# A change to a kernel

A Trainium2 kernel in raw Bass. Each change is traced through the code before it is run; then its result is given, and at the end why.

## The inputs

From the reference program:

~~~python
D_MODEL = 1024
BATCH = 1
SEQ = 512
DEPTH = 1
HEAD_DIM = 64
A_Q_HEADS = 6
A_KV_HEADS = 2
A_GROUPS = A_Q_HEADS // A_KV_HEADS
B_Q_HEADS = 6
B_KV_HEADS = 2
B_GROUPS = B_Q_HEADS // B_KV_HEADS
M_HEADS = 4
N_MEM = 256
GRID_W = 64
Q_BLOCK = 128
WINDOW = 128
ROPE_THETA = 10000.0
N_BRANCHES = 3
N_EXPERTS = 32
TOP_K = 4
D_EXPERT = D_MODEL
SWIGLU_ALPHA = 1.702
SWIGLU_LIMIT = 7.0
MOE_BLOCK = 128
EPS = 1e-6
A_Q = A_Q_HEADS * HEAD_DIM
A_KV = A_KV_HEADS * HEAD_DIM
B_Q = B_Q_HEADS * HEAD_DIM
B_KV = B_KV_HEADS * HEAD_DIM
M_Q = M_HEADS * HEAD_DIM
GATE_W = N_BRANCHES * D_MODEL
IN_WIDTH = A_Q + 2 * A_KV + B_Q + 2 * B_KV + M_Q + GATE_W
kernel_name = "hybrid_gated_gqa_window_memory_moe_encoder"
_drawn_inputs = setup_inputs
def setup_inputs(seed: int = 0) -> dict:
    key = jax.random.key(seed)
    ks = jax.random.split(key, 24)
    f32 = jnp.float32
    w = lambda k, shape, fan_in: jax.random.normal(k, shape, f32) * fan_in ** -0.5
    gain = lambda k, shape: 1.0 + 0.02 * jax.random.normal(k, shape, f32)
    small = lambda k, shape, sc: sc * jax.random.normal(k, shape, f32)
    L = DEPTH
    return {
        "x": jax.random.normal(ks[0], (BATCH, SEQ, D_MODEL), f32),
        "mem": jax.random.normal(ks[1], (BATCH, N_MEM, D_MODEL), f32),
        "norm_mix": gain(ks[2], (L, D_MODEL)),
        "w_in": w(ks[3], (L, D_MODEL, IN_WIDTH), D_MODEL),
        "q_norm_a": gain(ks[4], (L, HEAD_DIM)),
        "k_norm_a": gain(ks[5], (L, HEAD_DIM)),
        "sink_b": small(ks[6], (L, B_Q_HEADS), 0.5),
        "norm_mem": gain(ks[7], (L, D_MODEL)),
        "w_mem_kv": w(ks[8], (L, D_MODEL, 2 * M_Q), D_MODEL),
        "w_branch_a": w(ks[9], (L, A_Q, D_MODEL), A_Q),
        "w_branch_b": w(ks[10], (L, B_Q, D_MODEL), B_Q),
        "w_branch_m": w(ks[11], (L, M_Q, D_MODEL), M_Q),
        "w_out": w(ks[12], (L, D_MODEL, D_MODEL), D_MODEL),
        "norm_ffn": gain(ks[13], (L, D_MODEL)),
        "w_router": w(ks[14], (L, D_MODEL, N_EXPERTS), D_MODEL),
        "b_router": small(ks[15], (L, N_EXPERTS), 0.01),
        "w_gate_up": w(ks[16], (L, N_EXPERTS, D_MODEL, 2 * D_EXPERT), D_MODEL),
        "b_gate_up": small(ks[17], (L, N_EXPERTS, 2 * D_EXPERT), 0.02),
        "w_down": w(ks[18], (L, N_EXPERTS, D_EXPERT, D_MODEL), D_EXPERT),
        "b_down": small(ks[19], (L, N_EXPERTS, D_MODEL), 0.02),
        "norm_final": gain(ks[20], (D_MODEL,)),
    }
def setup_inputs(seed=0):
    import zlib
    import numpy as np
    out = dict(_drawn_inputs(seed))
    spreads = {}
    factors = {'norm_mix': 3.018,
     'q_norm_a': 6.422,
     'k_norm_a': 7.023,
     'sink_b': 61.576,
     'norm_mem': 5.471,
     'b_gate_up': 18.361,
     'b_down': 21.312,
     'norm_final': 8.678,
     'norm_ffn': 4.428,
     'b_router': 6.634}
    for name, (base, spread) in spreads.items():
        noise = np.random.default_rng([zlib.crc32(name.encode()), seed]).standard_normal(out[name].shape)
        drawn = base * np.exp(spread * noise) if base else spread * noise
        out[name] = __import__('jax').numpy.asarray(drawn.astype(out[name].dtype))
    for name, factor in factors.items():
        out[name] = (out[name] * factor).astype(out[name].dtype)
    return out
~~~

## The kernel

This version passes the check below. Parts that the changes do not touch are left out, as marked.

~~~python
from contextlib import ExitStack
import numpy as np
import concourse.bass as bass
from concourse import mybir
ALU = mybir.AluOpType
ACT = mybir.ActivationFunctionType
AX_X = mybir.AxisListType.X
F32 = mybir.dt.float32
F32R = mybir.dt.float32r
BF16 = mybir.dt.bfloat16
I32 = mybir.dt.int32
U32 = mybir.dt.uint32
P = 128
D = 1024
SEQ = 512
TB = SEQ // P
KD = D // P
N_MEM = 256
MB = N_MEM // P
HD = 64
N_Q = 6
GROUPS = 3
M_HEADS = 4
GRID_W = 64
EPS = 1e-6
SCALE = HD ** -0.5
MASKED = -1e30
N_EXP = 32
TOP_K = 4
ALPHA = 1.702
LIMIT = 7.0
SLOTS = 96
MAX_JOBS = (SEQ * TOP_K + N_EXP * (SLOTS - 1)) // SLOTS + 1
MOST_BLOCKS = -(-SEQ // SLOTS)
MIN_PAIRS = SEQ * TOP_K // SLOTS // 2
NJ = MAX_JOBS + MAX_JOBS % 2 + 1
QA, KA, VA = 0, 384, 512
QB, KB, VB = 640, 1024, 1152
QM, GATES = 1280, 1536
COLS = 512
UNIT = KD * COLS
W_ROPE = 4 * TB * HD
def constants():
    pos = np.arange(SEQ, dtype=np.int32)
    def cos_sin(p, d):
        inv = np.float32(10000.0) ** (-np.arange(0, d, 2, dtype=np.float32) / np.float32(d))
        ang = p.astype(np.float32)[:, None] * inv[None, :].astype(np.float32)
        c, s = np.cos(ang), np.sin(ang)
        return np.concatenate([c, c], 1), np.concatenate([-s, s], 1)
# ... lines 50 to 56 left out
    for t in range(TB):
        cols[:, t] = t * P + p
    cols[:, 4] = SEQ + p
    cols[:, 5] = -(SEQ + p)
    cols[:, 6] = p
    cols[:, 7] = 1.0
    before = (p[:, None] < p[None, :]).astype(np.float32)
# ... lines 64 to 69 left out
    def __init__(self, eng, sem, start=0):
        self.eng, self.sem, self.n = eng, sem, start
    def inc(self, ins):
        ins.then_inc(self.sem, 1)
        self.n += 1
    def link(self, ins):
        self.inc(ins)
        self.eng.wait_ge(self.sem, self.n)
def encoder_kernel(nc, x, mem, norm_mix, w_in, q_norm_a, k_norm_a, sink_b, norm_mem, w_mem_kv,
# ... lines 79 to 81 left out
    with ctx:
        KIB = 1024
        base = -(-nc.sbuf_base // 32) * 32
        ctx.enter_context(nc.sbuf_tensor("whole_sbuf", [P, (nc.sbuf_usable_end - base - 64) // 4], F32))
        def sb(name, shape, dt, at):
            return nc.alloc_sbuf_tensor_at(name, shape, dt, offset=base + at)
        def sem(name):
            return ctx.enter_context(nc.semaphore(name))
# ... lines 90 to 98 left out
        probs = sb("probs", [P, TB, COLS], F32, 120 * KIB)
        y_hi = sb("y_hi", [P, KD, SEQ], F32R, 96 * KIB)
        y_lo = sb("y_lo", [P, KD, SEQ], F32R, 112 * KIB)
        h_hi = sb("h_hi", [P, KD, SEQ], F32R, 128 * KIB)
        h_lo = sb("h_lo", [P, KD, SEQ], F32R, 144 * KIB)
        mem_hi = sb("mem_hi", [P, KD, N_MEM], F32R, 160 * KIB)
        mem_lo = sb("mem_lo", [P, KD, N_MEM], F32R, 168 * KIB)
        y_t = sb("y_t", [P, KD, SEQ], F32, 160 * KIB)
        kv_mem = sb("kv_mem", [P, MB, COLS], F32, 166 * KIB)
        merged = sb("merged", [P, TB, D], F32, 160 * KIB)
        h2 = sb("h2", [P, TB, D], F32, 160 * KIB)
        bias_f = sb("bias_f", [96, 3 * D], F32, 176 * KIB)
        q_t = sb("q_t", [P, N_Q, SEQ], F32, 176 * KIB)
        k_t = sb("k_t", [P, SEQ], F32, 188 * KIB)
        probs_t = sb("probs_t", [P, TB, SEQ], F32, 190 * KIB)
        rope_sb = sb("rope_sb", [P, 2, TB, HD], F32, 190 * KIB)
        rope_cos = sb("rope_cos", [P, 512], F32, 194 * KIB)
# ... lines 116 to 125 left out
        def small(name, shape, dt):
            nonlocal at
            t = sb(name, shape, dt, at)
            size = int(np.prod(shape[1:])) * (2 if dt == BF16 else 4)
            at += -(-size // 32) * 32
            return t
# ... lines 132 to 159 left out
        before = small("before", [P, P], F32)
# ... lines 161 to 181 left out
        zeros_e = small("zeros_e", [P, N_EXP], F32)
        assert at <= 128 * KIB
        place_t = sb("place_t", [N_EXP, TB, P], F32, 128 * KIB)
        gate_t = sb("gate_t", [N_EXP, TB, P], F32, 130 * KIB)
        logits_t = sb("logits_t", [N_EXP, TB, P], F32, 132 * KIB)
        xt_hi = sb("xt_hi", [P, KD, SLOTS], F32R, 160 * KIB)
        xt_lo = sb("xt_lo", [P, KD, SLOTS], F32R, 164 * KIB)
        xg = [sb(f"xg{i}", [SLOTS, D], F32, (168 + 4 * i) * KIB) for i in range(2)]
        at_hi = sb("at_hi", [P, KD, SLOTS], F32R, 176 * KIB)
        at_lo = sb("at_lo", [P, KD, SLOTS], F32R, 180 * KIB)
        g_sb = sb("g_sb", [SLOTS, COLS], F32, 184 * KIB)
        sg_sb = sb("sg_sb", [SLOTS, COLS], F32, 186 * KIB)
        act_sb = sb("act_sb", [SLOTS, COLS], F32, 188 * KIB)
        y_sb = sb("y_sb", [SLOTS, D], F32, 190 * KIB)
        slot_hot = sb("slot_hot", [P, TB, SLOTS], F32, 194 * KIB)
        at = 196 * KIB
        place_job = small("place_job", [P, TB, NJ], F32)
        gate_job = small("gate_job", [P, TB, NJ], F32)
        job_hot_b = small("job_hot_b", [96, NJ], BF16)
        expert_b = small("expert_b", [96, 2, SLOTS], BF16)
        slot_rhs = small("slot_rhs", [P, TB, 4], F32)
        slot_miss = small("slot_miss", [SLOTS, 2], F32)
        slot_row = small("slot_row", [SLOTS, 2], I32)
        no_row = small("no_row", [SLOTS, 1], I32)
        sum_row = small("sum_row", [SLOTS, 2], I32)
        slot_gate = small("slot_gate", [SLOTS, 2], F32)
        job_table = small("job_table", [1, 2, 64], I32)
        table_end = small("table_end", [1, 1], F32)
        mark_sb = small("mark_sb", [1, 1], F32)
        assert at <= 200 * KIB
        xf = sb("xf", [P, TB, D], F32, 96 * KIB)
        final_gain = sb("final_gain", [P, D], F32, 112 * KIB)
        final_stat = sb("final_stat", [P, 4, TB], F32, 206 * KIB + 1824)
        f_ss, f_ms, f_rt, f_rstd = (final_stat[:, n, :] for n in range(4))
        ps = ctx.enter_context(nc.psum_tensor("ps", [P, 8, 512], F32))
        h2_rows = nc.dram_tensor("h2_rows", (SEQ + SLOTS, D), F32).ap()
        x_rows = nc.dram_tensor("x_rows", (SEQ + SLOTS, D), F32).ap()
        x_in = [sem(f"x_in{t}") for t in range(TB)]
        mem_in = sem("mem_in")
        const_in = sem("const_in")
        gains_in = sem("gains_in")
        ident_in = sem("ident_in")
        rope_in = sem("rope_in")
        rope_b_in = sem("rope_b_in")
        band_in = sem("band_in")
        bias_in = sem("bias_in")
        raw_in = [sem(f"raw_in{i}") for i in range(2)]
        first_in = sem("first_in")
        part_in = [sem(f"part_in{i}") for i in range(8)]
        x2_in = sem("x2_in")
        router_in = sem("router_in")
        ones_ready = sem("ones_ready")
        pool_chain = sem("pool_chain")
        dve_chain = sem("dve_chain")
        sq_done = sem("sq_done")
        ms_ready = sem("ms_ready")
        rt_ready = sem("rt_ready")
        tr_ps_gain = sem("tr_ps_gain")
        gains_ready = sem("gains_ready")
        rstd_ready = sem("rstd_ready")
        tr_ps = sem("tr_ps")
        h_hi_done = sem("h_hi_done")
        h_lo_done = sem("h_lo_done")
        wh_done = sem("wh_done")
        wl_done = sem("wl_done")
        gemm_ps = sem("gemm_ps")
        proj_done = sem("proj_done")
        rope_done = sem("rope_done")
        band_ready = sem("band_ready")
        q_zero = sem("q_zero")
        qk_ps = sem("qk_ps")
        qk_low = sem("qk_low")
        qk_high = sem("qk_high")
        score_ps = sem("score_ps")
        max_ready = sem("max_ready")
        exp_done = sem("exp_done")
        sink_done = sem("sink_done")
        probs_ready = sem("probs_ready")
        pt_ps = sem("pt_ps")
        pt_done = sem("pt_done")
        y_ps = sem("y_ps")
        y_done = sem("y_done")
        y_hi_done = sem("y_hi_done")
        y_lo_done = sem("y_lo_done")
        gate_done = sem("gate_done")
        gated_done = sem("gated_done")
        merge_done = sem("merge_done")
        mt_ps = sem("mt_ps")
        m_hi_done = sem("m_hi_done")
        m_lo_done = sem("m_lo_done")
        x2_done = sem("x2_done")
        sq2_done = sem("sq2_done")
        ms2_ready = sem("ms2_ready")
        rt2_ready = sem("rt2_ready")
        h2_done = sem("h2_done")
        h2t_ps = sem("h2t_ps")
        h2t_a = sem("h2t_a")
        h2t_d = sem("h2t_d")
        lt_ps = sem("lt_ps")
        lt_sb = sem("lt_sb")
        lg_ps = sem("lg_ps")
        rows_out = sem("rows_out")
        top_ready = sem("top_ready")
        top_exp = sem("top_exp")
        chosen_ready = sem("chosen_ready")
        place_ps = sem("place_ps")
        blocks_ready = sem("blocks_ready")
        blocks_ps = sem("blocks_ps")
        hot_ready = sem("hot_ready")
        hot_ps = sem("hot_ps")
        place_ready = sem("place_ready")
        placet_ps = sem("placet_ps")
        placet_ready = sem("placet_ready")
        jobs_ps = sem("jobs_ps")
        table_ready = sem("table_ready")
        slot_hot_ready = sem("slot_hot_ready")
        slot_ps = sem("slot_ps")
        slot_ready = sem("slot_ready")
        moe_chain = sem("moe_chain")
        xg_in = [sem(f"xg_in{i}") for i in range(2)]
        xt_ps = sem("xt_ps")
        xt_hi_done = sem("xt_hi_done")
        xt_lo_done = sem("xt_lo_done")
        g_ready = sem("g_ready")
        sg_ready = sem("sg_ready")
        act_clamped = sem("act_clamped")
        act_ready = sem("act_ready")
        at_ps = sem("at_ps")
        at_hi_done = sem("at_hi_done")
        at_lo_done = sem("at_lo_done")
        y_ready = sem("y_ready")
        added = sem("added")
        marked = sem("marked")
        rows_kept = sem("rows_kept")
        xf_in = [sem(f"xf_in{t}") for t in range(TB)]
        fgain_in = sem("fgain_in")
        fsq_done = sem("fsq_done")
        fms_ready = sem("fms_ready")
        frt_ready = sem("frt_ready")
        out_ready = sem("out_ready")
        out_done = sem("out_done")
        w_in_k = w_in[0].rearrange("(k p) n -> p k n", p=P)
        w_kv_k = w_mem_kv[0].rearrange("(k p) n -> p k n", p=P)
        w_out_k = w_out[0].rearrange("(k p) n -> p k n", p=P)
        def kview(t, k, n):
            return t[:, 0:k * n].rearrange("p (k n) -> p k n", k=k)
        def unit_parts(u):
            r = kview(raw[u % 2], KD, COLS)
            if u < 3:
                return [(r, w_in_k[:, :, u * COLS:(u + 1) * COLS])]
            if u == 3:
                return [(r, w_kv_k)]
            if u >= 16:
                return [(r, w_out_k[:, :, (u - 16) * COLS:(u - 15) * COLS])]
            half, branch = (u - 4) // 2 // 3, (u - 4) // 2 % 3
            if u % 2 == 0:
                c = GATES + branch * D + half * COLS
                return [(r, w_in_k[:, :, c:c + COLS])]
            n = slice(half * COLS, (half + 1) * COLS)
            if branch == 2:
                return [(r[:, 0:2, :], w_branch_m[0].rearrange("(k p) n -> p k n", p=P)[:, :, n])]
            w = (w_branch_a, w_branch_b)[branch][0].rearrange("(g j d) n -> g d j n", g=2, d=HD)
            return [(r[HD * g:HD * (g + 1), 0:GROUPS, :], w[g][:, :, n]) for g in range(2)]
        UNITS = 18
        BANK = [0 if u == 3 else 4 * (u % 2) for u in range(18)]
        UNIT_K = [KD] * 4 + [KD, 3, KD, 3, KD, 2] * 2 + [KD, KD]
        UNIT_TB = [TB, TB, TB, MB] + [TB] * 14
        GEMMS = [0]
        for n in UNIT_TB:
            GEMMS.append(GEMMS[-1] + n)
        RAW_BASE, loads = [], [0, 0]
        for u in range(UNITS):
            loads[u % 2] += 16 * len(unit_parts(u))
            RAW_BASE.append(loads[u % 2])
        def halves(u):
            mid = (UNIT_K[u] + 1) // 2
            return ((0, mid), (mid, UNIT_K[u]))
        def split_high(act, u):
            if u >= 2:
                act.wait_ge(gemm_ps, GEMMS[u - 1])
            for a, b in halves(u):
                act.wait_ge(*((first_in, 16) if u == a == 0 else (raw_in[u % 2], RAW_BASE[u])))
                nc.scalar.activation(wh[u % 2][:, a * COLS:b * COLS], raw[u % 2][:, a * COLS:b * COLS],
                                     ACT.Copy).then_inc(wh_done, 1)
        def split_low(dve, u, parts=(0, 1)):
            for n in parts:
                a, b = halves(u)[n]
                dve.wait_ge(wh_done, 2 * u + n + 1)
                nc.vector.tensor_tensor(wl[u % 2][:, a * COLS:b * COLS], raw[u % 2][:, a * COLS:b * COLS],
                                        wh[u % 2][:, a * COLS:b * COLS].bitcast(F32), ALU.subtract).then_inc(wl_done, 1)
        HEADS = [("a", GROUPS * g + j, g, j) for g in range(2) for j in range(GROUPS)]
        HEADS += [("m", m // 2 + GROUPS * (m % 2), m % 2, 6 + m // 2) for m in range(M_HEADS)]
        HEADS += [("b", GROUPS * g + j, g, GROUPS + j) for g in range(2) for j in range(GROUPS)]
        NH = len(HEADS)
        FIRST = {n: "amb".index(HEADS[n][0]) for n in range(NH) if n == 0 or HEADS[n][0] != HEADS[n - 1][0]}
        FIRST_B = M_HEADS + N_Q
        WIDTH = {"m": N_MEM, "a": SEQ, "b": 3 * P}
        PAIRS = (GROUPS, M_HEADS // 2, GROUPS)
        PREP_BANKS = [0, 4, 7, 11]
        PREP_LOW = [0, 4, 7, 11]
        PREP_HIGH = [0, 3, 5, 8]
        def window(qb):
            lo, hi = max(qb - 1, 0), min(qb + 2, TB)
            return lo, hi, lo - (qb - 1)
        wgu = w_gate_up[0].rearrange("e (k p) n -> e p k n", p=P)
        wdn = w_down[0].rearrange("e (k p) n -> e p k n", p=P)
        PARTS, HALF = 12, UNIT // 2
        RAW_SLOTS, SPLIT_SLOTS = 8, 6
        LEAD = 4
        def expert_part(e, p):
            c, f = p // 2, p % 2
            if c < 4:
                n = (c % 2) * D + (c // 2) * COLS
                return wgu[e, :, 4 * f:4 * f + 4, n:n + COLS]
            k = 4 * (c - 4) + 2 * f
            return wdn[e, :, k:k + 2, :]
        def half_of(ring, m, slots):
            m = m % slots
            return ring[m // 2][:, (m % 2) * HALF:(m % 2 + 1) * HALF]
        def raw_part(m):
            t = half_of(raw, m, RAW_SLOTS)
            return t.rearrange("p (k n) -> p k n", n=COLS if m % PARTS < 8 else D)
        W1, G1 = 2 * UNITS, GEMMS[UNITS]
        def wait_low(eng, i, m):
            eng.wait_ge(wl_done, i * (2 * PARTS) + (W1 + m + 1))
        def wait_raw(eng, i, m):
            eng.wait_ge(part_in[m % RAW_SLOTS], i * 48 + 16 * (m // RAW_SLOTS + 1))
        CHAIN, FIRST_CHAIN = 3, 1
        block = ctx.enter_context(nc.Block())
        @block.sync
        def _(sp):
            sp.dma_start(ident[:], fixed[:, 0:P]).then_inc(ident_in, 16)
            for t in range(TB):
                sp.dma_start(x_sb[:, t, :], x[0, t * P:(t + 1) * P, :]).then_inc(x_in[t], 16)
            def load_unit(u):
                if u >= 2:
                    sp.wait_ge(wl_done, 2 * (u - 1))
                for dst, src in unit_parts(u):
                    sp.dma_start(dst, src).then_inc(raw_in[u % 2], 16)
            mid = KD // 2
            sp.dma_start(kview(raw[0], KD, COLS)[:, 0:mid, :], w_in_k[:, 0:mid, 0:COLS]).then_inc(first_in, 16)
# ... lines 423 to 448 left out
            for m in range(4):
                sp.wait_ge(wl_done, 2 * (UNITS - 1 + m // 2))
                sp.dma_start(raw_part(m), expert_part(0, m)).then_inc(part_in[m], 16)
            sp.dma_start(h2_rows[SEQ:SEQ + SLOTS, :], x[0, 0:SLOTS, :]).then_inc(rows_out, 16)
            sp.wait_ge(wl_done, 2 * UNITS + 1)
            sp.dma_start(raw_part(8), expert_part(0, 8)).then_inc(part_in[0], 16)
# ... lines 455 to 459 left out
            def load_part(e, i, m):
                if m >= RAW_SLOTS:
                    wait_low(sp, i, m - RAW_SLOTS)
                sp.dma_start(raw_part(m), expert_part(e, m % PARTS)).then_inc(part_in[m % RAW_SLOTS], 16)
            sp.wait_ge(table_ready, 1)
            for m in range(9, RAW_SLOTS + LEAD):
                load_part(0, 0, m)
            sp.wait_ge(xg_in[0], 16)
            for m in (6, 7):
                load_part(0, 0, m)
# ... lines 470 to 473 left out
            with sp.Fori(0, pairs_but_one) as i:
                for b in range(2):
                    e = sp.value_load(job_table[0:1, 0, bass.ds(i * 2 + b + 2, 1)], min_val=0, max_val=N_EXP - 1)
                    for p in range(PARTS):
                        load_part(e, i, 2 * PARTS + b * PARTS + p)
# ... lines 479 to 490 left out
        def _(act):
# ... lines 492 to 510 left out
            def take_mem():
                for q in range(KD // 2):
                    act.wait_ge(tr_ps, KD + q + 1)
                    for k in (2 * q, 2 * q + 1):
                        ins = nc.scalar.activation(mem_hi[:, k, :], ps[:, 4 + q, (k % 2) * N_MEM:(k % 2 + 1) * N_MEM], ACT.Identity,
                                                   scale=gains[:, KD + k:KD + k + 1])
                    ins.then_inc(h_hi_done, 1)
            def take_proj(u, pieces, row=0):
                for t in range(UNIT_TB[u]):
                    if u == 0 and t == 2:
                        take_mem()
                    act.wait_ge(gemm_ps, GEMMS[u] + t + 1)
                    for dst, a, b in pieces(t):
                        src, n = ps[:, BANK[u] + t, a:b], b - a
                        if n == N_Q * HD:
                            dst = dst.rearrange("p (j g d) -> p g j d", g=2, d=HD)
                            src = src.rearrange("p (g j d) -> p g j d", g=2, d=HD)
                        ins = nc.scalar.activation(dst, src, ACT.Copy, scale=row_rstd[:, row + t:row + t + 1])
                    ins.then_inc(proj_done, 1)
# ... lines 530 to 537 left out
            def prepare(b):
                for j in range(PAIRS[b]):
                    act.wait_ge(qk_ps, PREP_BANKS[b] + j + 1)
                    nc.scalar.activation(q_t[0:HD, j, :], ps[0:HD, 4 + j, :], ACT.Copy).then_inc(qk_low, 1)
                act.wait_ge(qk_ps, PREP_BANKS[b + 1])
                nc.scalar.activation(k_t[:], ps[:, 4 + PAIRS[b], :], ACT.Copy).then_inc(qk_low, 1)
# ... lines 544 to 557 left out
            def take_probs_t(n):
                kind = HEADS[n][0]
                if n:
                    act.wait_ge(y_ps, n)
                for qb in range(TB):
                    act.wait_ge(pt_ps, TB * n + qb + 1)
                    lo, hi = window(qb)[:2] if kind == "b" else (0, WIDTH[kind] // P)
                    nc.scalar.activation(probs_t[:, lo:hi, qb * P:(qb + 1) * P],
                                         ps[:, 4 + qb % 2, 0:(hi - lo) * P].rearrange("p (c q) -> p c q", q=P),
                                         ACT.Copy).then_inc(pt_done, 1)
            def take_y(n):
                half, chunk = HEADS[n][2:]
                act.wait_ge(y_ps, n + 1)
                nc.scalar.activation(y_t[HD * half:HD * (half + 1), chunk, :], ps[HD * half:HD * (half + 1), 6 + n % 2, :],
                                     ACT.Copy).then_inc(y_done, 1)
# ... lines 573 to 589 left out
                if n == 1:
                    split_high(act, 5)
            act.wait_ge(y_done, NH)
            nc.scalar.activation(y_hi[:], y_t[:], ACT.Copy).then_inc(y_hi_done, 1)
            def take_merged(ks):
                for k in ks:
                    act.wait_ge(mt_ps, k + 1)
                    nc.scalar.activation(h_hi[:, k, :], ps[:, k, :], ACT.Copy).then_inc(m_hi_done, 1)
            for i in range(6):
                g = 4 + 2 * i
                for t in range(TB):
                    act.wait_ge(gemm_ps, GEMMS[g] + t + 1)
                    if i:
                        act.wait_ge(gated_done, TB * (i - 1) + t + 1)
                    nc.scalar.activation(gate_sb[:, t, :], ps[:, t, :], ACT.Sigmoid, scale=row_rstd[:, t:t + 1]).then_inc(gate_done, 1)
                if i == 5:
                    take_merged(range(KD // 2))
                split_high(act, g + 2)
                split_high(act, g + 3)
            take_merged(range(KD // 2, KD))
            def moe_high(i, m):
                wait_raw(act, i, m)
                if m >= SPLIT_SLOTS or not isinstance(i, int):
                    act.wait_ge(gemm_ps, i * (2 * PARTS) + (G1 + m - SPLIT_SLOTS + 1))
                nc.scalar.activation(half_of(wh, m, SPLIT_SLOTS), half_of(raw, m, RAW_SLOTS), ACT.Copy).then_inc(wh_done, 1)
            def square(t):
                act.wait_ge(x2_done, TB + t + 1)
                if t:
                    act.wait_ge(sq2_done, t)
                nc.scalar.activation(ps[:, 2:4, :], x2[:, t, :].rearrange("p (a n) -> p a n", a=2), ACT.Square,
                                     accum_out=row_ss[:, t:t + 1]).then_inc(sq2_done, 1)
                act.wait_ge(ms2_ready, t + 1)
                nc.scalar.activation(row_rt[:, t:t + 1], row_ms[:, t:t + 1], ACT.Sqrt).then_inc(rt2_ready, 1)
            def take_h2(t):
                act.wait_ge(h2t_ps, t + 1)
                if t:
                    act.wait_ge(lt_ps, t)
                nc.scalar.activation(h2_t[:, 0:4, :], ps[:, 0, :].rearrange("p (k m) -> p k m", k=4),
                                     ACT.Copy).then_inc(h2t_a, 1)
            act.wait_ge(gemm_ps, GEMMS[17])
            for m in range(2):
                moe_high(0, m)
            for t in range(TB):
                square(t)
                if t == TB - 1:
                    act.wait_ge(gemm_ps, GEMMS[UNITS])
                    moe_high(0, 2)
                if t:
                    take_h2(t - 1)
            for m in range(3, LEAD):
                moe_high(0, m)
            take_h2(TB - 1)
            for t in range(TB):
                act.wait_ge(top_ready, t + 1)
                nc.scalar.activation(top_e[:, t, :], top_v[:, t, 0:TOP_K], ACT.Exp, bias=top_neg[:, t:t + 1],
                                     accum_out=top_sum[:, t:t + 1]).then_inc(top_exp, 1)
            def take_xt(n, h):
                act.wait_ge(xt_ps, n * 2 + h + 1)
                nc.scalar.activation(xt_hi[:, 4 * h:4 * h + 4, :], ps[:, 7 - h, 0:4 * SLOTS].rearrange("p (k m) -> p k m", k=4),
                                     ACT.Copy).then_inc(xt_hi_done, 1)
            act.wait_ge(table_ready, 1)
            take_xt(0, 0)
            take_xt(0, 1)
            n_pairs = act.value_load(job_table[0:1, 1, 0:1], min_val=MIN_PAIRS, max_val=NJ // 2)
            with act.Fori(0, n_pairs) as i:
                for b in range(2):
                    j = i * 2 + b
                    def take_act(h):
                        act.wait_ge(at_ps, j * 2 + h + 1)
                        nc.scalar.activation(at_hi[:, 4 * h:4 * h + 4, :], ps[:, 7 - h, 0:4 * SLOTS].rearrange("p (k m) -> p k m", k=4),
                                             ACT.Copy).then_inc(at_hi_done, 1)
                    for p in range(PARTS):
                        if p == 6 or p == 10:
                            take_act(p // 10)
                        moe_high(i, b * PARTS + p + LEAD)
                        if p == 2 or p == 6:
                            act.wait_ge(g_ready, j * 2 + p // 6 + 1)
                            nc.scalar.activation(sg_sb[:], g_sb[:], ACT.Sigmoid, scale=ALPHA).then_inc(sg_ready, 1)
                        if p >= 10:
                            take_xt(j + 1, p - 10)
                    act.wait_ge(gemm_ps, j * PARTS + (G1 + PARTS))
                    act.wait_ge(added, j * 16 + 16)
                    act.wait_ge(slot_ready, j + 1)
                    for n in range(2):
                        nc.scalar.activation(y_sb[:, n * COLS:(n + 1) * COLS], ps[0:SLOTS, 4 + n, :], ACT.Copy,
                                             scale=slot_gate[:, b:b + 1]).then_inc(y_ready, 1)
            for t in range(TB):
                act.wait_ge(xf_in[t], 16)
                nc.scalar.activation(ps[:, 2 * t:2 * t + 2, :], xf[:, t, :].rearrange("p (a n) -> p a n", a=2), ACT.Square,
                                     accum_out=f_ss[:, t:t + 1]).then_inc(fsq_done, 1)
                act.wait_ge(fms_ready, t + 1)
                nc.scalar.activation(f_rt[:, t:t + 1], f_ms[:, t:t + 1], ACT.Sqrt).then_inc(frt_ready, 1)
        @block.gpsimd
        def _(pool):
            step = Tally(pool, pool_chain)
            pool.dma_start(band[:, 0:2, :], fixed[:, 3 * P + 8:5 * P + 8].rearrange("p (a n) -> p a n", a=2)).then_inc(band_in, 16)
            pool.dma_start(ident_b[:], fixed[:, 0:P]).then_inc(band_in, 16)
            nc.gpsimd.memset(ones[:], 1.0)
            nc.gpsimd.memset(band[:, 2, :], MASKED).then_inc(ones_ready, 1)
            for g in range(3):
                rows = slice(N_EXP * g, N_EXP * (g + 1))
                pool.dma_start(bias_f[rows, 0:2 * D], b_gate_up[0]).then_inc(bias_in, 16)
                pool.dma_start(bias_f[rows, 2 * D:3 * D], b_down[0]).then_inc(bias_in, 16)
            pool.wait_ge(bias_in, 96)
            def to_parts(rows):
                step.inc(nc.gpsimd.tensor_copy(bias_gu[rows, :], bias_f[rows, 0:2 * D]))
                step.link(nc.gpsimd.tensor_copy(bias_down[rows, :], bias_f[rows, 2 * D:3 * D]))
            def take_off(rows):
                step.inc(nc.gpsimd.tensor_tensor(bias_f[rows, 0:2 * D], bias_f[rows, 0:2 * D], bias_gu[rows, :], ALU.subtract))
                step.link(nc.gpsimd.tensor_tensor(bias_f[rows, 2 * D:3 * D], bias_f[rows, 2 * D:3 * D], bias_down[rows, :],
                                                  ALU.subtract))
            to_parts(slice(0, 96))
            for lo in (32, 64):
                take_off(slice(lo, lo + 32))
                to_parts(slice(lo, lo + 32))
            take_off(slice(64, 96))
            to_parts(slice(64, 96))
            nc.gpsimd.memset(q_t[:], 0.0).then_inc(q_zero, 1)
            def gather(n, s):
                nc.gpsimd.indirect_dma_start(out=xg[s][:], out_offset=None, in_=h2_rows,
                                             in_offset=bass.IndirectOffsetOnAxis(ap=slot_row[:, s:s + 1], axis=0)).then_inc(xg_in[s], 16)
            def mark(marks):
                pool.wait_ge(marked, marks + 2)
                nc.gpsimd.tensor_tensor(mark_sb[:], ones[0:1, 0:1], ones[0:1, 0:1], ALU.mult).then_inc(marked, 1)
            pool.dma_start(x_rows[SEQ:SEQ + SLOTS, :], x[0, 0:SLOTS, :]).then_inc(added, 16)
            pool.wait_ge(rows_out, 16 * (1 + 2 * TB))
            nc.gpsimd.memset(mark_sb[:], 0.0).then_inc(marked, 1)
            nc.gpsimd.memset(no_row[:], 0).then_inc(marked, 1)
            nc.gpsimd.memset(sum_row[:], 0).then_inc(rows_kept, 1)
            pool.wait_ge(slot_ready, 1)
            gather(0, 0)
            n_pairs = pool.value_load(job_table[0:1, 1, 0:1], min_val=MIN_PAIRS, max_val=NJ // 2)
            pool.wait_ge(marked, 2)
            with pool.Fori(0, n_pairs) as i:
                for b in range(2):
                    j = i * 2 + b
                    pool.wait_ge(rows_kept, j + 1)
                    nc.gpsimd.tensor_tensor(sum_row[:, b:b + 1], slot_row[:, b:b + 1], no_row[:], ALU.add).then_inc(rows_kept, 1)
                    pool.wait_ge(slot_ready, j + 2)
                    mark(j * 2)
                    gather(j + 1, 1 - b)
                    pool.wait_ge(y_ready, j * 2 + 2)
                    pool.wait_ge(added, j * 16 + 16)
                    pool.wait_ge(rows_kept, j + 2)
                    mark(j * 2 + 1)
                    nc.gpsimd.indirect_dma_start(out=x_rows, out_offset=bass.IndirectOffsetOnAxis(ap=sum_row[:, b:b + 1], axis=0),
                                                 in_=y_sb[:], in_offset=None, compute_op=ALU.add).then_inc(added, 16)
            pool.wait_ge(added, n_pairs * 32 + 16)
            for s in range(2):
                pool.wait_ge(xg_in[s], n_pairs * 16 + 16 * (1 - s))
        @block.vector
        def _(dve):
            step = Tally(dve, dve_chain)
            dve.wait_ge(tr_ps_gain, 1)
            nc.vector.tensor_copy(gains[:], ps[:, 0, 0:2 * KD]).then_inc(gains_ready, 1)
            dve.wait_ge(gains_ready, 1)
            for k in range(KD):
                dve.wait_ge(h_hi_done, k + 1)
                nc.vector.scalar_tensor_tensor(out=h_lo[:, k, :], in0=ps[:, k, :], scalar=gains[:, k:k + 1],
                                               in1=h_hi[:, k, :].bitcast(F32), op0=ALU.mult, op1=ALU.subtract).then_inc(h_lo_done, 1)
            split_low(dve, 0)
            split_low(dve, 1)
            dve.wait_ge(sq_done, TB + MB)
            nc.vector.tensor_scalar(row_ms[:, 0:6], row_ss[:, 0:6], 1.0 / D, EPS, ALU.mult, ALU.add).then_inc(ms_ready, 1)
            dve.wait_ge(rt_ready, 1)
            nc.vector.reciprocal(row_rstd[:, 0:6], row_rt[:, 0:6]).then_inc(rstd_ready, 1)
            for q in range(KD // 2):
                dve.wait_ge(h_hi_done, KD + q + 1)
                for k in (2 * q, 2 * q + 1):
                    ins = nc.vector.scalar_tensor_tensor(out=mem_lo[:, k, :], in0=ps[:, 4 + q, (k % 2) * N_MEM:(k % 2 + 1) * N_MEM],
                                                         scalar=gains[:, KD + k:KD + k + 1], in1=mem_hi[:, k, :].bitcast(F32),
                                                         op0=ALU.mult, op1=ALU.subtract)
                ins.then_inc(h_lo_done, 1)
            split_low(dve, 2)
            dve.wait_ge(rope_in, 16 * 10)
            dve.wait_ge(proj_done, TB)
            step.link(nc.vector.tensor_tensor(squares[:], proj[:, :, 0:COLS], proj[:, :, 0:COLS], ALU.mult))
            step.link(nc.vector.tensor_reduce(head_ss[:], squares[:].rearrange("p t (h d) -> p (t h) d", d=HD), AX_X, ALU.add))
            nc.vector.tensor_scalar(head_ss[:], head_ss[:], 1.0 / HD, EPS, ALU.mult, ALU.add).then_inc(ms_ready, 1)
            dve.wait_ge(rt_ready, 2)
            step.link(nc.vector.reciprocal(head_ss[:], head_rt[:]))
            heads = [proj[:, t, 0:COLS].rearrange("p (h d) -> p h d", d=HD) for t in range(TB)]
            for t in range(TB):
                step.inc(nc.vector.tensor_tensor(heads[t], heads[t],
                                                 head_ss[:, 8 * t:8 * t + 8].rearrange("p (h a) -> p h a", a=1).to_broadcast([P, 8, HD]), ALU.mult))
            dve.wait_ge(dve_chain, step.n)
            for t in range(TB):
                step.inc(nc.vector.tensor_tensor(heads[t], heads[t], head_gain[:], ALU.mult))
            dve.wait_ge(dve_chain, step.n)
            def rotate(t, c0, table, by_cos, by_sin, groups):
                v = proj[:, t, c0:c0 + COLS]
                w = HD // groups // 2
                step.inc(nc.vector.tensor_tensor(by_cos[:].rearrange("p (h d) -> p h d", d=HD), v.rearrange("p (h d) -> p h d", d=HD),
                                                 table[:, 0, t, :].rearrange("p (h d) -> p h d", h=1).to_broadcast([P, 8, HD]), ALU.mult))
                for s in range(2):
                    o = by_sin[:].rearrange("p (h g s w) -> p h g s w", g=groups, s=2, w=w)[:, :, :, s, :]
                    a = v.rearrange("p (h g s w) -> p h g s w", g=groups, s=2, w=w)[:, :, :, 1 - s, :]
                    m = table[:, 1, t, :].rearrange("p (h g s w) -> p h g s w", h=1, g=groups, s=2, w=w)[:, :, :, s, :]
                    step.inc(nc.vector.tensor_tensor(o, a, m.to_broadcast([P, 8, groups, w]), ALU.mult))
                dve.wait_ge(dve_chain, step.n)
                total = nc.vector.tensor_tensor(v, by_cos[:], by_sin[:], ALU.add)
                if table is rope_b and t == TB - 1:
                    total.then_inc(rope_done, 1)
                else:
                    step.link(total)
            for t in range(TB):
                rotate(t, QA, rope_sb, rope_cos, rope_sin, 2)
            nc.vector.tensor_scalar(sinks8[:], sinks[:].rearrange("p (h a) -> p h a", a=1).to_broadcast([P, N_Q, TB]), 1.0 / SCALE, None,
                                    ALU.mult).then_inc(rope_done, 1)
            split_low(dve, 3)
            split_low(dve, 4)
            def prepare(b):
                for j in range(PAIRS[b]):
                    dve.wait_ge(qk_ps, PREP_BANKS[b] + j + 1)
                    nc.vector.tensor_copy(q_t[HD:P, GROUPS + j, :], ps[HD:P, 4 + j, :]).then_inc(qk_high, 1)
            def maxima(n, half):
                kind, h = HEADS[n][:2]
                qs = slice(2 * half, 2 * half + 2)
                dve.wait_ge(score_ps, TB * n + 2 * half + 2)
                m = head_max[:, n % 2, qs]
                step.link(nc.vector.tensor_reduce(m, ps[:, qs, 0:WIDTH[kind]], AX_X, ALU.max))
                if kind == "b":
                    step.link(nc.vector.tensor_tensor(m, m, sinks8[:, h, qs], ALU.max))
                nc.vector.tensor_scalar(neg_max[:, n % 2, qs], m, -SCALE, None, ALU.mult).then_inc(max_ready, 1)
            def normalise(n, half):
                kind = HEADS[n][0]
                qs = slice(2 * half, 2 * half + 2)
                total = row_sum[:, n % 2, qs]
                dve.wait_ge(exp_done, TB * n + 2 * half + 2)
                if kind == "b":
                    dve.wait_ge(sink_done, 2 * (n - FIRST_B) + half + 1)
                    step.link(nc.vector.tensor_tensor(total, total, sink_exp[:, n % 2, qs], ALU.add))
                step.link(nc.vector.reciprocal(row_inv[:, n % 2, qs], total))
                for qb in range(2 * half, 2 * half + 2):
                    p = probs[:, qb, 0:WIDTH[kind]]
                    nc.vector.tensor_scalar(p, p, row_inv[:, n % 2, qb:qb + 1], None, ALU.mult).then_inc(probs_ready, 1)
            dve.wait_ge(q_zero, 1)
            for n in range(NH):
                if n in FIRST:
                    if n:
                        dve.wait_ge(score_ps, TB * n)
                    prepare(FIRST[n])
                for half in range(2):
                    maxima(n, half)
                for half in range(2):
                    normalise(n, half)
                if n < TB:
                    dve.wait_ge(proj_done, 3 * TB)
                    if n == 0:
                        dve.wait_ge(rope_b_in, 16)
                    rotate(n, QB, rope_b, rope_b_cos, rope_b_sin, 1)
# ... lines 841 to 845 left out
            def take_merged(ks):
                for k in ks:
                    dve.wait_ge(m_hi_done, k + 1)
                    nc.vector.tensor_tensor(h_lo[:, k, :], ps[:, k, :], h_hi[:, k, :].bitcast(F32), ALU.subtract).then_inc(m_lo_done, 1)
# ... lines 850 to 873 left out
            def moe_low(i, m):
                dve.wait_ge(wh_done, i * (2 * PARTS) + (W1 + m + 1))
                nc.vector.tensor_tensor(half_of(wl, m, SPLIT_SLOTS), half_of(raw, m, RAW_SLOTS),
                                        half_of(wh, m, SPLIT_SLOTS).bitcast(F32), ALU.subtract).then_inc(wl_done, 1)
            def add_x(n, t):
                dve.wait_ge(gemm_ps, GEMMS[16 + n] + t + 1)
                v = x2[:, t, n * COLS:(n + 1) * COLS]
                nc.vector.tensor_tensor(v, v, ps[:, 4 * n + t, :], ALU.add).then_inc(x2_done, 1)
            def norm_h2(t):
                dve.wait_ge(sq2_done, t + 1)
                nc.vector.tensor_scalar(row_ms[:, t:t + 1], row_ss[:, t:t + 1], 1.0 / D, EPS, ALU.mult, ALU.add).then_inc(ms2_ready, 1)
                dve.wait_ge(rt2_ready, t + 1)
                step.link(nc.vector.reciprocal(row_rstd[:, t:t + 1], row_rt[:, t:t + 1]))
                nc.vector.scalar_tensor_tensor(out=h2[:, t, :], in0=x2[:, t, :], scalar=row_rstd[:, t:t + 1], in1=ffn_gain[:],
                                               op0=ALU.mult, op1=ALU.mult).then_inc(h2_done, 1)
            def take_h2(t):
                dve.wait_ge(h2t_ps, t + 1)
                if t:
                    dve.wait_ge(lt_ps, t)
                nc.vector.tensor_copy(h2_t[:, 4:8, :], ps[:, 1, :].rearrange("p (k m) -> p k m", k=4)).then_inc(h2t_d, 1)
            def add_router_bias(t):
                dve.wait_ge(lt_ps, t + 1)
                nc.vector.tensor_scalar(logits_t[:, t, :], ps[0:N_EXP, 4 + t, 0:P], router_b[:, 0:1], None, ALU.add).then_inc(lt_sb, 1)
            def take_top(t):
                dve.wait_ge(lg_ps, t + 1)
                step.link(nc.vector.tensor_copy(logits[:, t, :], ps[:, 4 + t, P:P + N_EXP]))
                step.link(nc.vector.max(top_v[:, t, :], logits[:, t, :]))
                step.inc(nc.vector.max_index(top_i[:, t, :], top_v[:, t, :], logits[:, t, :]))
                nc.vector.tensor_scalar(top_neg[:, t:t + 1], top_v[:, t, 0:1], -1.0, None, ALU.mult).then_inc(top_ready, 1)
            experts = counter[:, 0:N_EXP].rearrange("p (e k) -> p e k", k=1).to_broadcast([P, N_EXP, TOP_K])
            def choose(t):
                dve.wait_ge(dve_chain, step.n)
                step.link(nc.vector.tensor_copy(top_if[:, t, :], top_i[:, t, :]))
                step.link(nc.vector.tensor_tensor(one_hot[:, t, :, :], experts,
                                                  top_if[:, t:t + 1, 0:TOP_K].to_broadcast([P, N_EXP, TOP_K]), ALU.is_equal))
                step.link(nc.vector.tensor_reduce(chosen[:, t, :], one_hot[:, t, :, :], AX_X, ALU.add))
                ins = nc.vector.tensor_tensor(chosen_sum[:, t + 1, :], chosen_sum[:, t, :], chosen[:, t, :], ALU.add)
                if t == TB - 1:
                    ins.then_inc(chosen_ready, 1)
                else:
                    step.inc(ins)
# ... lines 915 to 917 left out
            def first_slots():
                dve.wait_ge(dve_chain, step.n)
                for t in range(TB):
                    nc.vector.tensor_scalar(slot_hot[:, t, :], counter[:, 0:SLOTS], place[:, t, 0:1], None, ALU.is_equal)
                nc.vector.tensor_copy(slot_rhs[:, :, 2:3], route_gate[:, :, 0:1]).then_inc(slot_hot_ready, 1)
            def take_slots(n, s, chain):
                dve.wait_ge(slot_ps, n + 1)
                nc.vector.tensor_scalar(slot_miss[:, s:s + 1], ps[0:SLOTS, 7, 1:2], cols[0:SLOTS, 5:6], cols[0:SLOTS, 4:5],
                                        ALU.mult, ALU.add).then_inc(moe_chain, 1)
                nc.vector.tensor_copy(slot_gate[:, s:s + 1], ps[0:SLOTS, 7, 2:3])
                dve.wait_ge(moe_chain, chain)
                nc.vector.tensor_tensor(slot_row[:, s:s + 1], slot_miss[:, s:s + 1], ps[0:SLOTS, 7, 0:1], ALU.add).then_inc(slot_ready, 1)
            dve.wait_ge(x2_in, 16 * TB)
            for t in range(TB):
# ... lines 932 to 1002 left out
            def make_slots(n, s):
                for t in range(TB):
                    nc.vector.tensor_scalar(slot_hot[:, t, :], counter[:, 0:SLOTS], place_job[:, t, bass.ds(n, 1)], None, ALU.is_equal)
                nc.vector.tensor_copy(expert_b[:, s, :], job_hot_b[:, bass.ds(n, 1)].to_broadcast([96, SLOTS]))
                nc.vector.tensor_copy(slot_rhs[:, :, 2:3], gate_job[:, :, bass.ds(n, 1)]).then_inc(slot_hot_ready, 1)
            def low_t(dst, hi, h, done, ready, value):
                dve.wait_ge(ready, value)
                nc.vector.tensor_tensor(dst[:, 4 * h:4 * h + 4, :], ps[:, 7 - h, 0:4 * SLOTS].rearrange("p (k m) -> p k m", k=4),
                                        hi[:, 4 * h:4 * h + 4, :].bitcast(F32), ALU.subtract).then_inc(done, 1)
# ... lines 1012 to 1063 left out
        def _(pe):
            def three(bank, hi, lo, w_hi, w_lo, start, stop):
                nc.tensor.matmul(bank, hi, w_hi, start=start, stop=False)
                nc.tensor.matmul(bank, hi, w_lo, start=False, stop=False)
                return nc.tensor.matmul(bank, lo, w_hi, start=False, stop=stop)
            def gemm(u, hi, lo, free, ks=None, ready=None):
                n_k = UNIT_K[u]
# ... lines 1071 to 1084 left out
            def turn(bank, col, src):
                n = src.shape[0]
                return nc.tensor.transpose(ps[0:src.shape[1], bank, col:col + n], src, ident[0:n, 0:n])
# ... lines 1088 to 1124 left out
            def scores(n, qb):
# ... lines 1126 to 1137 left out
                if kind == "b":
                    lo, hi, off = window(qb)
                    nc.tensor.matmul(ps[:, qb, off * P:(off + hi - lo) * P], q_b, k_t[:, lo * P:hi * P],
                                     start=True, stop=False, skip_group_check=True)
                    nc.tensor.matmul(ps[:, qb, 0:P], ident_b[:], band[:, 0 if qb else 2, :],
                                     start=False, stop=False, skip_group_check=True)
                    last = nc.tensor.matmul(ps[:, qb, 2 * P:3 * P], ident_b[:], band[:, 1 if qb < TB - 1 else 2, :],
                                            start=False, stop=True, skip_group_check=True)
                else:
                    keys = k_t[:, (chunk - 6) * N_MEM:(chunk - 5) * N_MEM] if kind == "m" else k_t[:]
                    last = nc.tensor.matmul(ps[:, qb, 0:WIDTH[kind]], q_b, keys, start=True, stop=True)
                last.then_inc(score_ps, 1)
            def turn_probs(n, qb):
                kind = HEADS[n][0]
                pe.wait_ge(probs_ready, TB * n + qb + 1)
                if qb >= 2 or n:
                    pe.wait_ge(pt_done, TB * n + qb - 1)
                lo, hi, off = window(qb) if kind == "b" else (0, WIDTH[kind] // P, 0)
                for c in range(hi - lo):
                    last = turn(4 + qb % 2, c * P, probs[:, qb, (off + c) * P:(off + c + 1) * P])
                last.then_inc(pt_ps, 1)
# ... lines 1159 to 1188 left out
            def turn_merged(ks, free):
                if ks[0]:
                    pe.wait_ge(merge_done, 4 * TB)
                for k in ks:
                    free(k)
                    for t in range(TB):
                        last = turn(k, t * P, merged[:, t, k * P:(k + 1) * P])
                    last.then_inc(mt_ps, 1)
            for i in range(6):
                def gate_bank(t):
                    if i == 0:
                        pe.wait_ge(exp_done, TB * NH)
                    else:
                        pe.wait_ge(gate_done, TB * (i - 1) + t + 1)
                def branch_bank(t):
                    if i == 0:
                        pe.wait_ge(y_lo_done, 1)
                    else:
                        pe.wait_ge(gated_done, TB * (i - 1) + t + 1)
# ... lines 1208 to 1217 left out
            def turn_h2(t):
                pe.wait_ge(h2_done, t + 1)
                if t:
                    pe.wait_ge(h2t_a, t)
                    pe.wait_ge(h2t_d, t)
                for k in range(KD):
                    last = turn(k // 4, (k % 4) * P, h2[:, t, k * P:(k + 1) * P])
                last.then_inc(h2t_ps, 1)
            def route(t):
                pe.wait_ge(router_in, 64)
                pe.wait_ge(h2t_a, t + 1)
                pe.wait_ge(h2t_d, t + 1)
                for k in range(KD):
                    last = nc.tensor.matmul(ps[0:N_EXP, 4 + t, 0:P], router_w[:, k, :], h2_t[:, k, :], start=k == 0, stop=k == KD - 1)
                last.then_inc(lt_ps, 1)
            def turn_logits(t):
                pe.wait_ge(lt_sb, t + 1)
                turn(4 + t, P, logits_t[:, t, :]).then_inc(lg_ps, 1)
            def router_between(t):
                if t == 2:
                    turn_h2(0)
                if t == 3:
                    route(0)
                    turn_h2(1)
# ... lines 1242 to 1248 left out
            def slots(n):
                pe.wait_ge(slot_hot_ready, n + 1)
                for t in range(TB):
                    last = nc.tensor.matmul(ps[0:SLOTS, 7, 0:4], slot_hot[:, t, :], slot_rhs[:, t, :], start=t == 0, stop=t == TB - 1)
                last.then_inc(slot_ps, 1)
            pe.wait_ge(chosen_ready, 1)
            nc.tensor.matmul(ps[:, 0, 0:(TB + 1) * N_EXP], ones[:], chosen_sum[:].rearrange("p t e -> p (t e)"), start=True, stop=False,
                             skip_group_check=True)
            nc.tensor.matmul(ps[:, 0, 0:P], before[:], chosen[:].rearrange("p t e -> p (t e)"), start=False, stop=True,
                             skip_group_check=True).then_inc(place_ps, 1)
            pe.wait_ge(blocks_ready, 3)
# ... lines 1260 to 1275 left out
            def turn_tokens(s, h):
                for k in range(4):
                    last = turn(7 - h, k * SLOTS, xg[s][:, (4 * h + k) * P:(4 * h + k + 1) * P])
                last.then_inc(xt_ps, 1)
            def bias(bank, s, table, n):
                nc.tensor.matmul(bank, expert_b[:, s, :], table[:, n:n + COLS], start=True, stop=False)
            pe.wait_ge(slot_ready, 1)
            pe.wait_ge(table_ready, 1)
            pe.wait_ge(xg_in[0], 16)
            turn_tokens(0, 0)
            turn_tokens(0, 1)
            n_pairs = pe.value_load(job_table[0:1, 1, 0:1], min_val=MIN_PAIRS, max_val=NJ // 2)
            with pe.Fori(0, n_pairs) as i:
                for b in range(2):
                    j = i * 2 + b
                    def turn_act(h):
                        pe.wait_ge(act_ready, j * 2 + h + 1)
                        for k in range(4):
                            last = turn(7 - h, k * SLOTS, act_sb[:, k * P:(k + 1) * P])
                        last.then_inc(at_ps, 1)
                    for p in range(PARTS):
                        c, f = p // 2, p % 2
                        h_w, l_w = half_of(wh, p + b * PARTS, SPLIT_SLOTS), half_of(wl, p + b * PARTS, SPLIT_SLOTS)
                        if c < 4:
# ... lines 1300 to 1304 left out
                            for k in range(4):
                                kk, w = 4 * f + k, slice(k * COLS, (k + 1) * COLS)
                                last = three(ps[0:SLOTS, c, :], xt_hi[:, kk, :], xt_lo[:, kk, :], h_w[:, w], l_w[:, w], False, kk == KD - 1)
                            last.then_inc(gemm_ps, 1)
                        else:
# ... lines 1310 to 1316 left out
                            for k in range(2):
                                kk = 4 * (c - 4) + 2 * f + k
                                for n in range(2):
                                    w = slice(k * D + n * COLS, k * D + (n + 1) * COLS)
                                    last = three(ps[0:SLOTS, 4 + n, :], at_hi[:, kk, :], at_lo[:, kk, :], h_w[:, w], l_w[:, w], False, kk == KD - 1)
                                if p == 9 and k == 0:
                                    turn_act(1)
# ... lines 1324 to 1329 left out
                        if p == 9:
                            pe.wait_ge(xg_in[1 - b], i * 16 + (16 if b == 0 else 32))
                            turn_tokens(1 - b, 0)
                        if p == 10:
                            turn_tokens(1 - b, 1)
_INS = ["x", "mem", "norm_mix", "w_in", "q_norm_a", "k_norm_a", "sink_b", "norm_mem", "w_mem_kv", "w_branch_a", "w_branch_b",
        "w_branch_m", "w_out", "norm_ffn", "w_router", "b_router", "w_gate_up", "b_gate_up", "w_down", "b_down", "norm_final"]
def kernel(**inputs):
    import concourse.bacc as bacc
    from concourse.bass_utils import run_bass_kernel_spmd
    nc = bacc.Bacc("TRN2", target_bir_lowering=False, num_devices=1)
    fixed, rope = constants()
    arrays, args = {}, []
    for name, a in [(n, inputs[n]) for n in _INS] + [("fixed", fixed), ("rope", rope)]:
        a = np.ascontiguousarray(a)
        arrays[f"in_{name}"] = a
        args.append(nc.dram_tensor(f"in_{name}", a.shape, mybir.dt.from_np(a.dtype), kind="ExternalInput").ap())
    out = nc.dram_tensor("out_x", (1, SEQ, D), F32, kind="ExternalOutput").ap()
# ... lines 1348 to 1351 left out
~~~

## The check

Each version is built for the chip and then run in the instruction-level simulator with its race detector on. The run must end, and the outputs must be finite and agree with the reference within bounds. A version can fail by a data race, a semaphore race, a deadlock, NaN or inf, wrong values, a read of memory that it has not written, or a refusal by the build. The simulator fills memory that was never written with NaN and refuses most reads of bytes that still belong to an earlier tile. The race detector takes semaphore waits and drains, with what follows from them, as order. Queue order serves between TensorE's matmuls and transposes, except in the row-tile case below; on another engine it does not order a compute instruction's write after an earlier compute instruction's read, whatever the distance. It also counts as data races, when nothing orders them, two engines on one PSUM bank and 32-partition quadrant, reads included; two matmuls from different row tiles of one tiling mode into one bank and quadrant; and two Pool instructions in which different Q7 cores both read or both write the same 16 partitions, the cores being counted from each operand's start partition. A wait on an engine's compute instruction covers its earlier compute instructions. Most reads of SBUF or PSUM bytes last written under another tensor's name are refused, padding included.

## Change 1, to the kernel above

~~~diff
--- before.py
+++ after.py
@@ -299,6 +299,7 @@
         slot_ready = sem("slot_ready")
         moe_chain = sem("moe_chain")
         xg_in = [sem(f"xg_in{i}") for i in range(2)]
+        xg_clear = sem("xg_clear")
         xt_ps = sem("xt_ps")
         xt_hi_done = sem("xt_hi_done")
         xt_lo_done = sem("xt_lo_done")
@@ -707,7 +708,8 @@
             nc.gpsimd.memset(q_t[:], 0.0).then_inc(q_zero, 1)
             def gather(n, s):
                 nc.gpsimd.indirect_dma_start(out=xg[s][:], out_offset=None, in_=h2_rows,
-                                             in_offset=bass.IndirectOffsetOnAxis(ap=slot_row[:, s:s + 1], axis=0)).then_inc(xg_in[s], 16)
+                                             in_offset=bass.IndirectOffsetOnAxis(ap=slot_row[:, s:s + 1], axis=0),
+                                             bounds_check=SEQ - 1, oob_is_err=False).then_inc(xg_in[s], 16)
             def mark(marks):
                 pool.wait_ge(marked, marks + 2)
                 nc.gpsimd.tensor_tensor(mark_sb[:], ones[0:1, 0:1], ones[0:1, 0:1], ALU.mult).then_inc(marked, 1)
@@ -716,7 +718,11 @@
             nc.gpsimd.memset(mark_sb[:], 0.0).then_inc(marked, 1)
             nc.gpsimd.memset(no_row[:], 0).then_inc(marked, 1)
             nc.gpsimd.memset(sum_row[:], 0).then_inc(rows_kept, 1)
+            pool.wait_ge(h2t_ps, TB)
+            for s in range(2):
+                nc.gpsimd.memset(xg[s][:], 0.0).then_inc(xg_clear, 1)
             pool.wait_ge(slot_ready, 1)
+            pool.wait_ge(xg_clear, 2)
             gather(0, 0)
             n_pairs = pool.value_load(job_table[0:1, 1, 0:1], min_val=MIN_PAIRS, max_val=NJ // 2)
             pool.wait_ge(marked, 2)
~~~

### Trace

1. Hunks in order.
- Hunk 1 adds a semaphore `xg_clear`.
- Hunk 2 gives the gather `bounds_check=SEQ - 1, oob_is_err=False`. It touches `xg[s]`, `slot_row` and `xg_in[s]`, with limit 511.
- Hunk 3, on Pool before the first gather, adds `wait_ge(h2t_ps, TB)`, two memsets of `xg[s]` ([96, 1024] F32) that each increment `xg_clear`, and `wait_ge(xg_clear, 2)`.

2. Hunk 1, semaphores. The only increments are the two Pool memsets (0 to 2), and the only wait is for 2. No other increment can meet that wait, and nothing clears it. The printed declarations come to 120 semaphores, against the 256 on the core, of which some are reserved. Closed.

3. Hunk 2, which rows are skipped? `take_slots` computes `slot_miss` = hit * -(SEQ+p) + (SEQ+p), then adds the row sum. A filled slot has hit 1, so its row is the token, 0 to 511. An empty slot p has hit 0 and row 512+p, so 512 to 607. With limit 511 as the last legal index, token 511 is fetched and exactly the empty slots are dropped. `oob_is_err=False` makes that no error. The Trainium skill does not describe the bounds argument; the `SEQ - 1` form fits an inclusive last index.

4. What does `xg` then hold in an empty slot? On the first use of `xg[0]` (job 0) and `xg[1]` (job 1) it holds 0.0 from the memset. For job 2 in `xg[0]` an empty slot p keeps either zero or job 0's token row in p, which is finite h2 data. A last prefetched job with no tokens leaves its whole buffer as it was, and its semaphore is still awaited as `n_pairs * 16 + 16 * (1 - s)`. Skipping rows changes descriptors, while completion is still 16 per DMA.

5. Does a stale row reach an output? `turn_tokens` puts slot p in its own column of `xt_hi`/`xt_lo`. The matmuls give it its own row of the output, so no row mixes with another. `y_sb` is scaled by `slot_gate`, which for an empty slot is a sum over no hot row, so 0. Finite times 0 is 0. The scatter uses `sum_row`, a copy of the unfiltered `slot_row`, so that row goes to 512+p of `x_rows`, the padding. The scatter has no bounds argument, and `x_rows` has SEQ + SLOTS = 608 rows. Values stand.

6. Hunk 3, whose bytes are cleared? `xg[0]` lies at 168 to 172 KiB and `xg[1]` at 172 to 176 KiB. `h2` is 160 to 176 KiB with 4 KiB per t, so the memsets cover `h2[:, 2, :]` and `h2[:, 3, :]` on partitions 0 to 95. Can a reader of `h2` still be running? PE's `turn_h2(t)` increments `h2t_ps` on its last transpose, once per t, so 4 means t = 3 has been read; a wait on an instruction covers PE's earlier ones. The writes `h2_done` precede those transposes by `pe.wait_ge(h2_done, t + 1)`.

7. The stores of `h2` to `h2_rows` also read those bytes. Their issue is partly left out, but Pool has already passed `wait_ge(rows_out, 16 * (1 + 2 * TB))` = 144, a full count of one padding DMA and eight row DMAs, before the memsets. `merged`, `y_t`, `mem_lo` and `kv_mem` came earlier on the same bytes and precede `h2`'s own writes. `xt_hi` and `xt_lo` end at 168 KiB, so `take_xt` does not meet them. Other vector lines are left out; no printed line reads `h2` after its transposes.

8. Does the memset race with the gather? The DMA writes `xg[0]` after `wait_ge(xg_clear, 2)`, which covers both memsets. `gather(1, 1)` in the loop follows the same wait. The two memsets write different bytes, both from partition 0, so each Q7 core keeps its own 16 partitions. GpSimd writing F32 to SBUF is legal.

9. Could the new wait hang? `turn_h2(3)` needs `h2_done`, `h2t_a` and `h2t_d` from Vector and ScalarE, none of which needs this part of Pool; `slot_ready` comes later in the chain. Pool's earlier `rows_out` wait already depends on `h2`. No cycle.

10. First read under the name: `turn_tokens(0, 0)` waits for `xg_in[0]` 16. All 96 rows were written as `xg0` by the memset, and the skipped rows are therefore not old `h2` bytes. For `xg1`, `xg_in[1]` 16 stands after the same memsets. In later trips the overwriting of `xg[1 - b]` keeps its old guards, `slot_ready` j+2 and `mark`.

11. Weighing. No fault was found. The riskiest access is the memset over live `h2`, closed by `pool.wait_ge(h2t_ps, TB)` together with the `rows_out` wait of 144. The skipped rows are closed by the memset and by a zero `slot_gate`. What remains is the exact meaning of the bounds argument. The forecast is a pass.

Verdict before the run: it passes the check (chance of passing: 88 in 100).

### Result

The version passed the check. It also gave the right result on a Trainium2 chip.

## Why change 1 passed

A near version failed with a data race:

~~~text
RaceCondition: Single-core race (core 0)
WRITE(xg0_145) without proper synchronization with prior op READ(h2_75) which is PE instruction #1943, but this WRITE is only synchronized with PE instructions through #1933.
Prior Instruction I-5302 :  PE Matmult wait:S[h2t_d]>=2 out=[dt.float32@ps_set:[[4096, 128], [1, 128]]] in=[dt.float32@ident_109_set:[[128, 128], [1, 128]], dt.float32@h2_75_set+2048:[[4096, 128], [1, 128]]] start_tensor_calc=True stop_tensor_calc=True is_transpose=True tile_size=(128, 128) tile_position=(0, 0) 
Current Instruction I-1605 :  PL Memset out=[dt.float32@xg0_145_set:[[1024, 96], [1, 1024]]] mode=Const constant=0  update:S[xg_clear]++1
~~~

From that version to this one:

~~~diff
--- before.py
+++ after.py
@@ -719,4 +719,5 @@
             nc.gpsimd.memset(no_row[:], 0).then_inc(marked, 1)
             nc.gpsimd.memset(sum_row[:], 0).then_inc(rows_kept, 1)
+            pool.wait_ge(h2t_ps, TB)
             for s in range(2):
                 nc.gpsimd.memset(xg[s][:], 0.0).then_inc(xg_clear, 1)
~~~

The place most open to breaking is the clearing of `xg`. `xg[0]` at 168 KiB and `xg[1]` at 172 KiB, 4 KiB each, lie over `h2[:, 2, :]` and `h2[:, 3, :]`, which PE transposes in `turn_h2`. The new `pool.wait_ge(h2t_ps, TB)` holds the memsets until the last of four transposed token blocks is done.

The near version lacks only that line. Its message names the pair: the Pool memset I-1605 writing `xg0`, and PE transpose I-5302 reading `h2_75_set+2048`. Offset 2048 elements is t = 2, and the wait `h2t_d>=2` fits `turn_h2(2)`. Pool's other waits reached PE only through #1933, while that read is #1943. The earlier `rows_out` wait, 144, does not order those transposes.

The new bounds check is safe because empty slots, rows 512 to 607, keep zeros or an older finite token row. Such a slot has gate 0 and its scatter goes to padding row 512+p.

The deciding rule comes from the check and the message: a write after another engine's read needs order from semaphore waits or drains, and a wait on an engine's compute instruction covers its earlier compute instructions. The passing version also gave the right result on the chip; the near version on a chip is not run.

The trace in hindsight. Step 6 decided it: it placed both buffers over `h2` t = 2 and 3 and used `h2t_ps` 4 to cover the transposes, the very pair in the near version's message. One slip: step 7 says "`xt_hi` and `xt_lo` end at 168 KiB"; each holds 8 × 96 × 4 = 3072 bytes, so they end at 163 and 167 KiB, still clear of `xg`. Step 3 guessed the inclusive bound 511, and step 7 rested on left-out store lines for what `rows_out` counts. The passing run agrees with both in effect, without printing those lines.

To carry over. When a change adds an early write to a buffer that shares addresses with an older tensor, list every engine that reads the older tensor and find a wait for each; a wait on its DMA stores does not by itself cover PE's reads.
